# A change to a kernel

A Trainium2 kernel in raw Bass. Each change is traced through the code before it is run; then its result is given, and at the end why.

## The inputs

From the reference program:

~~~python
D_MODEL = 2048
BATCH = 1
SEQ = 256
DEPTH = 1
GMLP_CHUNK = 128
GMLP_GROUPS = 4
GMLP_GROUP_DIM = 128
GMLP_WIDTH = GMLP_GROUPS * GMLP_GROUP_DIM
DN_HEADS = 8
DN_HEAD_DIM = 128
DN_WIDTH = DN_HEADS * DN_HEAD_DIM
DN_CONV = 4
DN_CHUNK = 64
XA_HEADS = 4
XA_HEAD_DIM = 128
XA_WIDTH = XA_HEADS * XA_HEAD_DIM
N_MEM = 256
MIX_WIDTH = GMLP_WIDTH + DN_WIDTH + XA_WIDTH
EPS = 1e-6
SEG_WIDTHS = (GMLP_WIDTH, GMLP_WIDTH, GMLP_WIDTH,
              DN_WIDTH, DN_WIDTH, DN_WIDTH, DN_WIDTH, DN_HEADS, DN_HEADS,
              XA_WIDTH, XA_WIDTH)
IN_WIDTH = sum(SEG_WIDTHS)
SPLIT_POINTS = tuple(sum(SEG_WIDTHS[:i + 1]) for i in range(len(SEG_WIDTHS) - 1))
CHUNK = 64
Q_BLOCK = 2 * CHUNK
HEAD_DIM = 128
SB_HEADS = 8
FOX_HEADS = 8
SB_WIDTH = SB_HEADS * HEAD_DIM
FOX_WIDTH = FOX_HEADS * HEAD_DIM
IN_SPLITS = [SB_WIDTH, SB_WIDTH, SB_WIDTH,
             FOX_WIDTH, FOX_WIDTH, FOX_WIDTH,
             FOX_HEADS,
             D_MODEL, D_MODEL]
PEER_HEADS = 8
def setup_inputs(seed=0):
    out = dict(first_inputs(seed))
    for name, value in second_inputs(seed + 1).items():
        if name != "x":
            out[name + "_2"] = value
    return out
def setup_inputs(seed=0):
    import zlib
    import numpy as np
    out = dict(_drawn_inputs(seed))
    spreads = {}
    factors = {'mem_norm_g': 4.917,
     'norm_mix_gain_2': 2.681,
     'norm_final_gain_2': 7.358,
     'norm_ffn_gain_2': 4.768}
    for name, (base, spread) in spreads.items():
        noise = np.random.default_rng([zlib.crc32(name.encode()), seed]).standard_normal(out[name].shape)
        drawn = base * np.exp(spread * noise) if base else spread * noise
        out[name] = __import__('jax').numpy.asarray(drawn.astype(out[name].dtype))
    for name, factor in factors.items():
        out[name] = (out[name] * factor).astype(out[name].dtype)
    return out
~~~

## The kernel

This version passes the check below. Parts that the changes do not touch are left out, as marked.

~~~python
import concourse.bass as bass
from concourse import mybir
from concourse.alu_op_type import AluOpType as ALU
from contextlib import ExitStack
F32 = mybir.dt.float32
F32R = mybir.dt.float32r
U32 = mybir.dt.uint32
ACT = mybir.ActivationFunctionType
AX = mybir.AxisListType.X
P = 128
D = 2048
KT = D // P
S = 256
TT = S // P
EPS = 1e-6
SCALE = float(P) ** -0.5
NEG_INF = -1e30
DN_HEADS = 8
HEADS = 8
XA_HEADS = 4
GROUPS = 4
CHUNK = 64
CHUNKS = S // CHUNK
LEVELS = 6
TAPS = 4
TOPK = 16
RING = 4
HALF = KT // 2
ONEHOTS = 16
GATE_GROUPS = (1, 1, 2) * 4
KV_UNITS, IN_UNITS, OUT_UNITS, IN2_UNITS, BR_UNITS = 8, 52, KT, 80, KT // 2 * 2
EXPERT_CHUNKS = 8
CHUNK_UNITS = 2 * KT
U_KV = 0
U_IN = U_KV + KV_UNITS
U_OUT = U_IN + IN_UNITS
U_IN2 = U_OUT + OUT_UNITS
U_BR = U_IN2 + IN2_UNITS
U_OUT2 = U_BR + BR_UNITS
U_Q = U_OUT2 + OUT_UNITS
U_EXP = U_Q + OUT_UNITS
U_END = U_EXP + EXPERT_CHUNKS * CHUNK_UNITS
AHEAD = 3
IDENT, ONES, TRI_LE, TRI_LT, TRI_GT, C64_LE, C64_GT, IOTA, LEVEL0 = range(9)
NCONST = LEVEL0 + LEVELS
G_MEM, G_LN, G_FINAL, G_MIX, G_FFN, G_OUT = range(6)
def shape_constants():
    import numpy as np
    a, b = np.arange(P)[:, None], np.arange(P)[None, :]
    same = (a // CHUNK) == (b // CHUNK)
    rows = [a == b, a >= 0 * b, a <= b, a < b, a > b, same & (a <= b), same & (a > b), 0 * a + b]
    for lev in range(LEVELS):
        s = 1 << lev
        rows.append((a // (2 * s) == b // (2 * s)) & (a // s < b // s))
    return np.ascontiguousarray(np.stack([(r + 0 * b).astype(np.float32) for r in rows], 1))
def expert_order():
    order = [("up", e) for e in range(AHEAD)] + [("down", 0)]
    for e in range(AHEAD, EXPERT_CHUNKS):
        order += [("up", e), ("down", e - AHEAD + 1)]
    return order + [("down", e) for e in range(EXPERT_CHUNKS - AHEAD + 1, EXPERT_CHUNKS)]
ORDER = expert_order()
def first_unit(kind, e):
    return U_EXP + KT * ORDER.index((kind, e))
class Chain:
    def __init__(self, eng, sem):
        self.eng, self.sem, self.n, self.steps = eng, sem, 0, 0
    def __call__(self, ins):
        ins.then_inc(self.sem, 1)
        self.n = self.n + 1
        self.steps += 1
        self.eng.wait_ge(self.sem, self.n)
    def loop(self, start, end, per, body):
        base, s0 = self.n, self.steps
        with self.eng.Fori(start, end) as i:
            self.n = i * per + (base - start * per)
            body(i)
        assert self.steps - s0 == per, (self.steps - s0, per)
        self.n = base + (end - start) * per
def program(nc, ap, out, g_dram):
    ctx = ExitStack()
    with ctx:
        base = [16512]
        def at(name, shape, off, dt=F32):
            return nc.alloc_sbuf_tensor_at(name, shape, dt, offset=off)
        def take(nbytes):
            off = base[0]
            base[0] += (nbytes + 31) // 32 * 32
            assert base[0] <= 229344, base[0]
            return off
        def sem(name):
            return ctx.enter_context(nc.semaphore(name))
        K = 1024
        raw = at("raw", [P, RING, KT, P], take(32 * K))
        whi = at("whi", [P, 4, HALF, P], take(16 * K), F32R)
        wlo = at("wlo", [P, 4, HALF, P], take(16 * K), F32R)
        X = at("X", [P, KT, S], take(16 * K))
        o_T = take(16 * K)
        T16 = at("T16", [P, KT, S], o_T)
        o_hi, o_lo = take(16 * K), take(16 * K)
        xhi = at("xhi", [P, KT, S], o_hi, F32R)
        xlo = at("xlo", [P, KT, S], o_lo, F32R)
        cst = at("cst", [P, NCONST, P], take(NCONST * 512))
        gains = at("gains", [P, 6, KT], take(6 * KT * 4))
        cw = at("cw", [P, 24, TAPS], take(24 * TAPS * 4))
        wab_hi = at("wab_hi", [P, KT, 24], take(KT * 24 * 4), F32R)
        wab_lo = at("wab_lo", [P, KT, 24], take(KT * 24 * 4), F32R)
        small = at("small", [P, 48], take(192))
        rstd = at("rstd", [P, S], take(S * 4))
        o_A = base[0]
        A = lambda k: o_A + int(k * K)
        def c(n):
            return cst[:, n, :]
# ... lines 113 to 195 left out
        tlf = at("tlf", [P, 8, TOPK], A(61.5))
        gs = at("gs", [P, 8], A(62))
        rest = at("rest", [P, 2 * P], A(63))
        sel = at("sel", [P, 3, S], A(64.25))
        oh1 = at("oh1", [P, ONEHOTS, P], A(48))
        oh2 = at("oh2", [P, ONEHOTS, P], A(56))
        gst = at("gst", [P, 2, P, 16], A(32))
        offs = (o_T, A(0), A(16))
        hidden = [at(f"hidden{n}", [P, KT, S], o) for n, o in enumerate(offs)]
        hid_lower = [at(f"hid_lower{n}", [P, KT, S], o, F32R) for n, o in enumerate(offs)]
        hid_upper = at("hid_upper", [P, KT, S], A(32), F32R)
        gch = at("gch", [P, 16, KT, 16], A(48))
        banks = ctx.enter_context(nc.psum_tensor("banks", [P, 8, 512], F32))
        unit_ps = banks[:, 0:2, :]
        ps = banks[:, 2:8, :]
        psf = ps.rearrange("p b n -> p (b n)")
        ps_a = banks[:, 4:8, :].rearrange("p b n -> p (b n)")
        ps_b = banks[:, 0:4, :].rearrange("p b n -> p (b n)")
        raw_in = [sem(f"raw_in{r}") for r in range(RING)]
        hi_ready, lo_ready, pe_half = sem("hi_ready"), sem("lo_ready"), sem("pe_half")
        evac = [sem("evac0"), sem("evac1")]
        v_chain, a_chain = sem("v_chain"), sem("a_chain")
        cst_in, x_ld, ws_ld, sk_ld, out_st = (sem(n) for n in ("cst_in", "x_ld", "ws_ld", "sk_ld", "out_st"))
        mem_ld = [sem(f"mem_ld{q}") for q in range(4)]
        norm_sq, norm_sum, norm_std = (sem(n) for n in ("norm_sq", "norm_sum", "norm_std"))
        lin_src, lin_hi, lin_lo, lin_lo2 = sem("lin_src"), sem("lin_hi"), sem("lin_lo"), sem("lin_lo2")
        conv_y, conv_used = sem("conv_y"), sem("conv_used")
        signals = {}
        def sg(name):
            if name not in signals:
                signals[name] = sem(name)
            return signals[name]
        def gated(e):
            up = hid_upper if e < EXPERT_CHUNKS - 2 else (xhi, xlo)[e % 2]
            return up, hid_lower[e % 3]
        GH = HEADS // 2
        SCORES = GH * 3 * P
        at_banks = (ps_a, ps_b)
        za_g = [za[:].rearrange("p h n -> p (h n)")[:, g * SCORES:(g + 1) * SCORES] for g in range(2)]
        zb_g = [zb[:].rearrange("p h n -> p (h n)")[:, g * SCORES:(g + 1) * SCORES] for g in range(2)]
        def pq(g):
            two = banks[:, 6:8, :] if g % 2 == 0 else banks[:, 0:2, :]
            return two[:, 0, :], two[:, 1, :]
        block = ctx.enter_context(nc.Block())
        @block.sync
        def _(sp):
            for q in range(4):
                sp.dma_start(mem_in[:, 4 * q:4 * q + 4, :], ap["mem"][:, 4 * q:4 * q + 4, :]).then_inc(mem_ld[q], 16)
            sp.dma_start(cst[:], ap["consts"]).then_inc(cst_in, 16)
            sp.dma_start(gains[:], ap["gains"]).then_inc(cst_in, 16)
            sp.dma_start(cw[:], ap["conv"]).then_inc(cst_in, 16)
            sp.dma_start(wab[:], ap["w_abf"]).then_inc(cst_in, 16)
            sp.dma_start(small[:, 0:1], ap["dn_g"]).then_inc(cst_in, 16)
            sp.dma_start(small[:, 1:9], ap["gmlp_ln"]).then_inc(cst_in, 16)
            sp.dma_start(small[:, 16:48], ap["head_rows"]).then_inc(cst_in, 16)
            sp.dma_start(X[:], ap["x"]).then_inc(x_ld, 16)
            def load(src, u0, i, j):
                lead = i * 8 + (2 * (u0 + j) - 6)
                if not (isinstance(lead, int) and lead <= 0):
                    sp.wait_ge(lo_ready, lead)
                n = i * RING + j
                sp.dma_start(raw[:, j, :, :].rearrange("p k m -> p (k m)"),
                             src[bass.ds(n, 1)].rearrange("a p n -> p (a n)")).then_inc(raw_in[j], 16)
            def stream(src, n, u0, first=0):
                with sp.Fori(first, n // RING) as i:
                    for j in range(RING):
                        load(src, u0, i, j)
            for i in range(KV_UNITS // RING):
                for j in range(RING):
                    load(ap["w_kv"], U_KV, i, j)
            stream(ap["w_in"], 28, U_IN)
            sp.wait_ge(sg("xa_out"), 1)
            sp.dma_start(wst[:], ap["ws"]).then_inc(ws_ld, 16)
            sp.dma_start(bs_row[:], ap["bs"]).then_inc(ws_ld, 16)
            stream(ap["w_in"], IN_UNITS, U_IN, 28 // RING)
            for j in range(RING):
                load(ap["w_out"], U_OUT, 0, j)
            stream(ap["w_out"], OUT_UNITS, U_OUT, 1)
            stream(ap["w_in2"], IN2_UNITS, U_IN2)
            stream(ap["w_br"], BR_UNITS, U_BR)
            stream(ap["w_out2"], OUT_UNITS, U_OUT2)
            sp.wait_ge(lin_lo2, 2 * 6)
            sp.dma_start(skt[:], ap["sub_keys"]).then_inc(sk_ld, 16)
            stream(ap["w_q"], OUT_UNITS, U_Q)
            stream(ap["w_exp"], EXPERT_CHUNKS * CHUNK_UNITS, U_EXP)
        @block.gpsimd
        def _(pool):
            def lower(u0, u1):
                with pool.Fori(u0 // RING, u1 // RING) as i:
                    for j in range(RING):
                        for h in range(2):
                            s = (2 * j + h) % 4
                            pool.wait_ge(hi_ready, i * 8 + (2 * j + h + 1))
                            pool.tensor_tensor(wlo[:, s, :, :], raw[:, j, h * HALF:(h + 1) * HALF, :],
                                               whi[:, s, :, :].bitcast(F32), ALU.subtract).then_inc(lo_ready, 1)
            lower(0, U_OUT)
            pool.wait_ge(sg("exp_row"), 1)
            pool.wait_ge(sg("qk"), 1)
            pool.tensor_tensor(qkv[:, 0:8, :], qkv[:, 0:8, :], expr[:], ALU.mult).then_inc(sg("q_decayed"), 1)
            lower(U_OUT, U_END)
        @block.scalar
        def _(act):
            step = Chain(act, a_chain)
            def conv_unit(i, u0, d):
                j = d % RING
                act.wait_ge(raw_in[j], i * 16 + 16 * ((u0 + d) // RING + 1))
                for h in range(2):
                    lead = i * 8 + (2 * (u0 + d) + h - 3)
                    if not (isinstance(i, int) and lead <= 0):
                        act.wait_ge(pe_half, lead)
                    act.activation(whi[:, (2 * j + h) % 4, :, :], raw[:, j, h * HALF:(h + 1) * HALF, :],
                                   ACT.Copy).then_inc(hi_ready, 1)
            def segment(u0, n, body=None, first=False, after=None):
                def run(i):
                    for j in range(RING):
                        if u0 + j + 1 < U_END or not isinstance(i, int):
                            conv_unit(i, u0, j + 1)
                        if body:
                            body(i, j, u0)
                        if after and j in after:
                            after[j]()
                if after is not None:
                    assert n == RING
                    return run(0)
                if first:
                    run(0)
                with act.Fori(1 if first else 0, n // RING) as i:
                    run(i)
            def into(dst, func):
                def body(i, j, u0):
                    act.wait_ge(pe_half, i * 8 + (2 * (u0 + j) + 2))
                    act.activation(dst[:, bass.ds(i * RING + j, 1), :], unit_ps[:, j % 2:j % 2 + 1, 0:S], func
                                   ).then_inc(evac[j % 2], 1)
                return body
            def wait_units(u):
                act.wait_ge(evac[0], u // 2)
                act.wait_ge(evac[1], u // 2)
            def norm_squares(n, src, ready):
                for q in range(4):
                    act.wait_ge(*ready[q])
                    act.activation(T16[:, 4 * q:4 * q + 4, :], src[:, 4 * q:4 * q + 4, :], ACT.Square).then_inc(norm_sq, 1)
            def residual_segment(n, u0):
                segment(u0, 8)
                for q in range(4):
                    act.wait_ge(evac[0], (u0 + 4 * q + 4) // 2)
                    act.wait_ge(evac[1], (u0 + 4 * q + 4) // 2)
                    act.activation(T16[:, 4 * q:4 * q + 4, :], X[:, 4 * q:4 * q + 4, :], ACT.Square).then_inc(norm_sq, 1)
                    if q < 1 or (q < 2 and u0 + KT < U_END):
                        segment(u0 + 8 + 4 * q, 4)
                    elif q == 1:
                        segment(u0 + 12, 4, after={})
            def rsqrt_of(dst, sums, n):
                step(act.activation(dst, sums, ACT.Ln, scale=1.0 / n, bias=eps))
                return act.activation(dst, dst, ACT.Exp, scale=-0.5)
            def norm_root(n):
                act.wait_ge(norm_sum, n + 1)
                if n == 0:
                    act.wait_ge(sg("eps_set"), 1)
                rsqrt_of(rstd[:], psf[:, 0:S], D).then_inc(norm_std, 1)
            def upper(ready, src=T16):
                for q in range(4):
                    act.wait_ge(*ready[q])
                    act.activation(xhi[:, 4 * q:4 * q + 4, :], src[:, 4 * q:4 * q + 4, :], ACT.Copy).then_inc(lin_hi, 1)
# ... lines 359 to 388 left out
            def centred_squares():
                act.wait_ge(sg("ln_centred"), 1)
                act.activation(vsq[:], gv[:], ACT.Square).then_inc(sg("ln_sq"), 1)
            segment(U_IN + 24, 4, into(mixed[:, 8:12, :], ACT.Silu), after={1: centred_squares})
            def exp_sums():
                act.wait_ge(sg("gcol_in"), 1)
                act.activation(ecol[:], gcol[:], ACT.Exp).then_inc(sg("ecol"), 1)
            def layer_std():
                act.wait_ge(sg("ln_sqsum"), 1)
                rsqrt_of(rstd[:], psf[:, 1536:1536 + S], GROUPS * P).then_inc(sg("ln_std"), 1)
            def head_squares(w):
                if w == 0:
                    act.wait_ge(sg("sgu"), 1)
                act.activation(qk_sq[:], qkv[:, 8 * w:8 * w + 8, :], ACT.Square).then_inc(sg("qk_sq"), 1)
            def head_norms(w):
                act.wait_ge(sg("qk_ss"), w + 1)
                if w:
                    act.wait_ge(sg("qk_scaled"), w)
                rsqrt_of(qk_rs[:].rearrange("p h n -> p (h n)"), ps_a, 1).then_inc(sg("qk_rs"), 1)
            def conv_quad(i, after={}):
                for j in range(RING):
                    conv_unit(i, U_IN + 28, j + 1)
                    if i or j:
                        act.wait_ge(conv_y, i * 4 + j)
                        act.activation(qkv[:, bass.ds(i * RING + (j - 1), 1), :], ycv[:, (j + 1) % 2:(j + 1) % 2 + 1, :], ACT.Silu
                                       ).then_inc(conv_used, 1)
                    if j in after:
                        after[j]()
# ... lines 417 to 472 left out
            for g in range(2):
                act.wait_ge(sg("fx_max"), g + 1)
                for n in range(2 * GH):
                    src = za_g[g][:, n * P:(n + 1) * P] if n < GH else za_g[g][:, GH * P + (n - GH) * S:GH * P + (n - GH + 1) * S]
                    col = slice(2 * GH * g + n, 2 * GH * g + n + 1)
                    act.activation(src, src, ACT.Exp, bias=nfx[:, col], accum_out=rfx[:, col]).then_inc(sg("fx_exp"), 1)
            for g in range(2):
                act.wait_ge(sg("fx_pt_mm"), g + 1)
# ... lines 481 to 488 left out
            def gather(g16):
                b = g16 % 2
                if g16 >= 2:
                    act.wait_ge(sg(f"gate_store{b}"), g16 // 2 * 16)
                for q in range(4):
                    act.wait_ge(sg("gate_mm"), g16 * 16 + (4 * q + 4))
                    act.activation(gst[:, b, :, 4 * q:4 * q + 4].rearrange("p e t -> p t e"),
                                   ps[:, q, :].rearrange("p (t e) -> p t e", t=4), ACT.Copy).then_inc(sg("gate_out"), 1)
                act.wait_ge(sg("gate_out"), g16 * 4 + 4)
                act.dma_start(g_dram[g16],
                              gst[:, b, :, :].rearrange("p e t -> p (e t)")).then_inc(sg(f"gate_store{b}"), 16)
            def load_gates(e):
                if e:
                    act.wait_ge(sg("gates_used"), 4 * e)
                else:
                    for b in range(2):
                        act.wait_ge(sg(f"gate_store{b}"), 8 * 16)
                act.dma_start(gch[:], g_dram[:, :, e * (KT * 16):(e + 1) * (KT * 16)].rearrange("g p n -> p g n")
                              ).then_inc(sg("gate_in"), 16)
            def exp_gates():
                act.wait_ge(sg("gate_arg"), 1)
                g3 = picks[:, :, 2, :]
                act.activation(g3, g3, ACT.Exp).then_inc(sg("gate_exp"), 1)
# ... lines 512 to 553 left out
        def _(dve):
            step = Chain(dve, v_chain)
            def norm(n, src, gain, dst, low=None, done=None):
                dve.wait_ge(norm_std, n + 1)
                for k in range(KT):
                    ins = dve.scalar_tensor_tensor(dst[:, k, :], src[:, k, :], gains[:, gain, k:k + 1], rstd[:],
                                                   ALU.mult, ALU.mult)
                    if k % 4 == 3:
                        ins.then_inc(lin_src if done is None else done, 1)
                    if done is None and k == 11:
                        lower_half(low, 0)
                if done is None:
                    lower_half(low, 1)
            def lower_half(n, half, src=T16):
                for q in (2 * half, 2 * half + 1):
                    dve.wait_ge(lin_hi, 4 * n + q + 1)
                    dve.tensor_tensor(xlo[:, 4 * q:4 * q + 4, :], src[:, 4 * q:4 * q + 4, :],
                                      xhi[:, 4 * q:4 * q + 4, :].bitcast(F32), ALU.subtract).then_inc((lin_lo, lin_lo2)[half], 1)
            def lower(n, src=T16):
                lower_half(n, 0, src)
                lower_half(n, 1, src)
            def segment(u0, n, body):
                with dve.Fori(0, n // RING) as i:
                    for j in range(RING):
                        dve.wait_ge(pe_half, i * 8 + (2 * (u0 + j) + 2))
                        body(i, j).then_inc(evac[j % 2], 1)
            def blk(t, i, j):
                return t[:, bass.ds(i * RING + j, 1), :]
            def into(dst, scale=None):
                def body(i, j):
                    src = unit_ps[:, j % 2:j % 2 + 1, 0:S]
                    if scale is None:
                        return dve.tensor_copy(blk(dst, i, j), src)
                    return dve.tensor_scalar(blk(dst, i, j), src, scale, None, ALU.mult)
                return body
            def add_to_x(i, j):
                return dve.tensor_tensor(blk(X, i, j), unit_ps[:, j % 2:j % 2 + 1, 0:S], blk(X, i, j), ALU.add)
            dve.memset(stage[:], 0.0).then_inc(sg("stage_zero"), 1)
            dve.wait_ge(cst_in, 16 * 7)
            dve.wait_ge(sg("wab_hi"), 1)
            dve.tensor_tensor(wab_lo[:], wab[:], wab_hi[:].bitcast(F32), ALU.subtract).then_inc(sg("wab_lo"), 1)
            dve.memset(eps, EPS).then_inc(sg("eps_set"), 1)
            for q in range(4):
                dve.wait_ge(mem_ld[q], 16)
            norm(0, mem_in, G_MEM, T16, 0)
            segment(U_KV, 4, into(mk))
            segment(U_KV + 4, 4, into(mvf))
            dve.wait_ge(evac[0], KV_UNITS // 2)
            dve.wait_ge(evac[1], KV_UNITS // 2)
            dve.wait_ge(x_ld, 16)
            dve.wait_ge(sg("mv_t"), 1)
# ... lines 605 to 610 left out
            dve.tensor_tensor(gbt[:].rearrange("p a b h -> p a (b h)"), psf[:, S:S + 32].rearrange("p (a n) -> p a n", a=TT),
                              ab_bias.unsqueeze(1).broadcast_to([P, TT, 16]), ALU.add).then_inc(sg("ab_in"), 1)
            f3 = lambda t: t[:].rearrange("p a n -> p (a n)")
            sc4 = psf[:, 1024:3072].rearrange("p (n m) -> p n m", m=S)
# ... lines 615 to 638 left out
            def conv(i):
                for j in range(RING):
                    s = stage[:, j % 2, :]
                    w = lambda k: cw[:, bass.ds(i * RING + j, 1), k:k + 1].rearrange("p a k -> p (a k)")
                    y = ycv[:, j % 2, :]
                    dve.wait_ge(pe_half, i * 8 + (2 * (U_IN + 28 + j) + 2))
                    dve.tensor_copy(s[:, TAPS - 1:], unit_ps[:, j % 2, 0:S]).then_inc(evac[j % 2], 1)
                    dve.wait_ge(evac[j % 2], i * 2 + ((U_IN + 28) // 2 + j // 2 + 1))
                    if j >= 2 or i:
                        dve.wait_ge(conv_used, i * 4 + (j - 1))
# ... lines 649 to 655 left out
            def scale_heads(w):
                t = qkv[:, 8 * w:8 * w + 8, :]
                dve.wait_ge(sg("qk_rs"), w + 1)
                dve.scalar_tensor_tensor(t, qk_rs[:], (SCALE, 1.0)[w], t, ALU.mult, ALU.mult).then_inc(sg("qk_scaled"), 1)
# ... lines 660 to 684 left out
            for h in range(8):
                for t in range(TT):
                    dve.tensor_scalar(dec[:, 2 * h + t, :], ps_a[:, h * S + t * P:h * S + (t + 1) * P],
                                      gcol[:, t, 0, h:h + 1], 0.0, ALU.subtract, ALU.min).then_inc(sg("dec_arg"), 1)
            dve.wait_ge(sg("k_t"), 1)
            for t in range(TT):
# ... lines 691 to 710 left out
            def level(lev, last=False):
                if not last:
                    for g in range(4):
                        m = cst[:, bass.ds(lev + (LEVEL0 + 1), 1), :].broadcast_to([P, 4, P])
                        dve.wait_ge(sg("inv_x"), lev * 4 + (g - 3))
                        dve.tensor_tensor(four(dec, g), four(at_, g), m, ALU.mult).then_inc(sg("inv_a"), 1)
                for g in range(4):
                    dve.wait_ge(sg("inv_pq"), lev * 4 + (g - 3))
                    step(dve.tensor_tensor(flat4(pt, g), flat4(pt, g), pq(g)[0], ALU.subtract))
                    dve.tensor_tensor(flat4(qt, g), flat4(qt, g), pq(g)[1], ALU.subtract).then_inc(sg("inv_upd"), 1)
            step.loop(1, LEVELS - 1, 4, level)
            level(LEVELS - 1, last=True)
            def finish(cch):
                cols = slice(cch * CHUNK, (cch + 1) * CHUNK)
                o, gate = odn[:, :, cols], mixed[:, 4:12, cols]
                dve.wait_ge(sg("odn_rs"), cch + 1)
                step(dve.scalar_tensor_tensor(o, o, small[:, 0:1], odn_rs[:, :, cols], ALU.mult, ALU.mult))
                dve.tensor_tensor(gate, gate, o, ALU.mult).then_inc(sg("mixed_done"), 1)
# ... lines 729 to 788 left out
            def keep_values(g, moved, kept):
                dve.wait_ge(moved, g + 1)
                dve.tensor_copy(values(g), at_banks[g][:, 0:GH * S]).then_inc(kept, 1)
# ... lines 792 to 825 left out
            with dve.Fori(0, BR_UNITS // 2) as i:
                ga = sga[:, bass.ds(i * 2, 2), :].rearrange("p a n -> p (a n)")
                gb = sgb[:, bass.ds(i * 2, 2), :].rearrange("p a n -> p (a n)")
                dve.wait_ge(pe_half, i * 4 + (2 * U_BR + 2))
                dve.tensor_tensor(ga, unit_ps[:, 0, :], ga, ALU.mult).then_inc(evac[0], 1)
                dve.wait_ge(pe_half, i * 4 + (2 * U_BR + 4))
                dve.tensor_tensor(gb, unit_ps[:, 1, :], gb, ALU.mult).then_inc(evac[1], 1)
                dve.wait_ge(evac[1], i + (U_BR // 2 + 1))
                dve.tensor_tensor(ga, ga, gb, ALU.add).then_inc(sg("merged"), 1)
            lower(5, sga)
            segment(U_OUT2, OUT_UNITS, add_to_x)
            norm(4, X, G_FFN, T16, 6)
            dve.wait_ge(lin_lo2, 14)
            segment(U_Q, OUT_UNITS, into(T16))
            def top16(vals, idx, src):
                work = rest[:, 0:src.shape[-1]]
                step(dve.max(vals[:, 0:8], src))
                step(dve.max_index(idx[:, 0:8], vals[:, 0:8], src))
                step(dve.match_replace(work, vals[:, 0:8], src, -3.0e38))
                step(dve.max(vals[:, 8:16], work))
                step(dve.max_index(idx[:, 8:16], vals[:, 8:16], work))
# ... lines 847 to 892 left out
            def onehots(g16):
                for b8 in range(0, ONEHOTS, 8):
                    if not isinstance(g16, int):
                        dve.wait_ge(sg("gate_mm"), g16 * ONEHOTS + (b8 + 8 - ONEHOTS))
                    row = sel[:, 1:2, bass.ds(g16 * ONEHOTS + b8, 8)].rearrange("p a n -> p (a n)")
                    dve.tensor_tensor(oh2[:, b8:b8 + 8, :], c(IOTA).unsqueeze(1).broadcast_to([P, 8, P]),
                                      row.unsqueeze(2).broadcast_to([P, 8, P]), ALU.is_equal).then_inc(sg("oh2"), 1)
                    for b in range(b8, b8 + 8):
                        col = lambda a: sel[:, a, bass.ds(g16 * ONEHOTS + b, 1)]
                        dve.tensor_scalar(oh1[:, b, :], c(IOTA), col(0), col(2), ALU.is_equal, ALU.mult).then_inc(sg("oh"), 1)
# ... lines 903 to 905 left out
            def gate_quarter(e, q):
                upper, lower_ = gated(e)
                if q == 0:
                    u = first_unit("up", e)
                    dve.wait_ge(evac[0], (u + KT) // 2)
                    dve.wait_ge(evac[1], (u + KT) // 2)
                    dve.wait_ge(sg("gate_in"), 16 * (e + 1))
                    if e >= EXPERT_CHUNKS - 2:
                        dve.wait_ge(pe_half, 2 * (first_unit("up", EXPERT_CHUNKS - 1) + KT))
                    elif e:
                        dve.wait_ge(pe_half, 2 * (first_unit("down", e - 1) + KT))
                ks = slice(4 * q, 4 * q + 4)
                h = hidden[e % 3][:, ks, :]
                h4 = h.rearrange("p a (g n) -> p a g n", g=16)
                dve.tensor_tensor(h4, h4, gch[:, :, ks, :].rearrange("p g a n -> p a g n"), ALU.mult).then_inc(sg("gates_used"), 1)
                dve.wait_ge(sg("gates_used"), 4 * e + q + 1)
                step(dve.tensor_copy(upper[:, ks, :], h))
                dve.tensor_tensor(lower_[:, ks, :], h, upper[:, ks, :].bitcast(F32), ALU.subtract).then_inc(sg("hid_lo"), 1)
            for e in range(EXPERT_CHUNKS):
                u0 = first_unit("down", e)
                if e < EXPERT_CHUNKS - 2:
                    for q in range(4):
                        gate_quarter(e, q)
                if e < EXPERT_CHUNKS - 3 or e == EXPERT_CHUNKS - 1:
                    segment(u0, KT, add_to_x)
                else:
                    for q in range(4):
                        gate_quarter(e + 1, q)
                        for j in range(4):
                            dve.wait_ge(pe_half, 2 * (u0 + 4 * q + j) + 2)
                            add_to_x(q, j).then_inc(evac[j % 2], 1)
            norm(5, X, G_OUT, T16, done=sg("result"))
        @block.tensor
        def _(pe):
            def mm(o, lhsT, rhs, start=True, stop=True, **k):
                return nc.tensor.matmul(o, lhsT, rhs, start=start, stop=stop, **k)
            def unit_body(u, j, hi, lo, par, paired=False, ready=None):
                s0 = (2 * j) % 4
                o = unit_ps[:, j % 2, :]
                if not (isinstance(par, int) and par == 0):
                    pe.wait_ge(evac[j % 2], par)
                for h in range(2):
                    if ready is not None and h == 0 and (j == 0 or paired):
                        pe.wait_ge((lin_lo, lin_lo2)[j], 2 * ready + 2)
                    if ready is not None and h == 1 and j == 0 and not paired:
                        pe.wait_ge(lin_lo2, 2 * ready + 2)
                    pe.wait_ge(lo_ready, u * 2 + (2 * j + h + 1))
                    for k in range(HALF):
                        if paired:
                            x = k + HALF * (j % 2)
                            oo, first, last = o[:, h * S:(h + 1) * S], k == 0, k == HALF - 1
                        else:
                            x = h * HALF + k
                            oo, first, last = o[:, 0:S], h == 0 and k == 0, h == 1 and k == HALF - 1
                        a, b = whi[:, s0 + h, k, :], wlo[:, s0 + h, k, :]
                        mm(oo, a, hi[:, x, :], start=first, stop=False)
                        mm(oo, a, lo[:, x, :], start=False, stop=False)
                        z = mm(oo, b, hi[:, x, :], start=False, stop=last)
                    z.then_inc(pe_half, 1)
            def segment(u0, n, paired=False, hi=xhi, lo=xlo, ready=None):
                first = int(ready is not None)
                for j in range(2 * first):
                    unit_body(u0, j, hi, lo, u0 // 2, paired, ready)
                with pe.Fori(first, n // 2) as i:
                    for j in range(2):
                        unit_body(i * 2 + u0, j, hi, lo, i + u0 // 2, paired)
            def norm_sums(n, quarters=range(4)):
                for q in quarters:
                    pe.wait_ge(norm_sq, 4 * n + q + 1)
                    for k in range(4 * q, 4 * q + 4):
                        z = mm(psf[:, 0:S], ones, T16[:, k, :], k == 0, k == KT - 1)
                if q == 3:
                    z.then_inc(norm_sum, 1)
            def residual_segment(n, u0, hi=xhi, lo=xlo, ready=None):
                segment(u0, 12, False, hi, lo, ready)
                norm_sums(n, (0, 1))
                segment(u0 + 12, 4, False, hi, lo)
                norm_sums(n, (2, 3))
            def tr(o, i, idn=None):
                return nc.tensor.transpose(o, i, ident if idn is None else idn)
            pe.wait_ge(cst_in, 16 * 7)
            norm_sums(0)
            segment(U_KV, KV_UNITS, ready=0)
            pe.wait_ge(evac[0], KV_UNITS // 2)
            pe.wait_ge(evac[1], KV_UNITS // 2)
            for t in range(TT):
                for h in range(XA_HEADS):
                    z = tr(psf[:, 1024 + (t * 4 + h) * P:1024 + (t * 4 + h + 1) * P], mvf[:, h, t * P:(t + 1) * P])
            z.then_inc(sg("mv_t"), 1)
            norm_sums(1)
            def narrow(col, n, done):
                for k in range(KT):
                    mm(psf[0:n, 0:S], wab_hi[:, k, col:col + n], xhi[:, k, :], k == 0, False)
                    mm(psf[0:n, 0:S], wab_hi[:, k, col:col + n], xlo[:, k, :], False, False)
                    z = mm(psf[0:n, 0:S], wab_lo[:, k, col:col + n], xhi[:, k, :], False, k == KT - 1)
                z.then_inc(done, 1)
            def by_token(rows, n, done):
                for t in range(TT):
                    z = tr(psf[:, S + t * n:S + (t + 1) * n], rows[:, t * P:(t + 1) * P], ident[0:n, 0:n])
                z.then_inc(done, 1)
            segment(U_IN, 4, ready=1)
            pe.wait_ge(sg("wab_lo"), 1)
            narrow(0, 16, sg("ab_mm"))
            segment(U_IN + 4, 4)
            pe.wait_ge(sg("ab_row"), 1)
            by_token(ab16, 16, sg("ab_t"))
            pe.wait_ge(sg("kv_done"), 1)
            pe.wait_ge(evac[0], U_IN // 2 + 2)
            pe.wait_ge(evac[1], U_IN // 2 + 2)
            for h in range(XA_HEADS):
                for t in range(TT):
# ... lines 1017 to 1033 left out
            z.then_inc(sg("xa_out"), 1)
            pe.wait_ge(evac[0], (U_IN + 20) // 2)
            pe.wait_ge(evac[1], (U_IN + 20) // 2)
            for g in range(GROUPS):
                z = mm(psf[:, 1024:1024 + S], ones, gv[:, g, :], g == 0, g == GROUPS - 1)
# ... lines 1039 to 1069 left out
            def head_sums(w):
                pe.wait_ge(sg("qk_sq"), w + 1)
                for h in range(8):
                    z = mm(ps_a[:, h * S:(h + 1) * S], ones, qk_sq[:, h, :])
                z.then_inc(sg("qk_ss"), 1)
# ... lines 1075 to 1080 left out
            segment(U_IN + 48, 4)
            def rows(dst, src, done):
                for h in range(8):
                    z = mm(dst[:, h * S:(h + 1) * S], ident[0:8, h:h + 1].to_broadcast([8, P]), src[:, :])
                z.then_inc(done, 1)
            pe.wait_ge(sg("gcol_in"), 1)
            pe.wait_ge(sg("qk_rs"), 2)
            rows(ps_a, gc8, sg("row_bc"))
            pe.wait_ge(evac[0], U_OUT // 2)
            pe.wait_ge(evac[1], U_OUT // 2)
            pe.wait_ge(sg("qk_scaled"), 2)
            for n in range(16):
# ... lines 1093 to 1140 left out
            def out_sums(cch):
                pe.wait_ge(sg("odn_sq"), cch + 1)
                if cch:
                    pe.wait_ge(sg("odn_rs"), cch)
                mm(ps[:, 5, :], ones, odn_sq[:, :, cch * CHUNK:(cch + 1) * CHUNK]).then_inc(sg("odn_ss"), 1)
# ... lines 1146 to 1170 left out
                z.then_inc(sg("o_mm"), 1)
            out_sums(CHUNKS - 1)
            residual_segment(2, U_OUT, ready=2)
            norm_sums(3)
            segment(U_IN2, 16, ready=3)
            narrow(16, 8, sg("f_mm"))
            segment(U_IN2 + 16, 16)
            pe.wait_ge(sg("f_row"), 1)
            by_token(f8, 8, sg("f_t"))
            segment(U_IN2 + 32, 16)
            pe.wait_ge(sg("f_col"), 1)
            mm(psf[0:8, 1024:1024 + P], fcol[:, 0, :], c(TRI_LE))
            mm(psf[0:8, 1024 + P:1024 + S], fcol[:, 0, :], ones, True, False)
            mm(psf[0:8, 1024 + P:1024 + S], fcol[:, 1, :], c(TRI_LE), False, True).then_inc(sg("cumf_mm"), 1)
            segment(U_IN2 + 48, 32)
            def wait_units(u):
                pe.wait_ge(evac[0], u // 2)
                pe.wait_ge(evac[1], u // 2)
            wait_units(U_BR)
            pe.wait_ge(sg("cumf"), 1)
            def values_by_token(v, g, done):
                for n in range(2 * GH):
                    z = tr(at_banks[g][:, n * P:(n + 1) * P], v[:, GH * g + n // 2, (n % 2) * P:(n % 2 + 1) * P])
                z.then_inc(done, 1)
            def weighted_values(g, done):
                w = zb_g[g]
                for h in range(GH):
                    o = at_banks[g][:, (GH + h) * S:(GH + h + 1) * S]
                    mm(o, vtk[:, GH * g + h, 0, :], w[:, h * S:(h + 1) * S], True, False)
                    z = mm(o[:, P:S], vtk[:, GH * g + h, 1, :], w[:, GH * S + h * P:GH * S + (h + 1) * P], False, True)
                z.then_inc(done, 1)
# ... lines 1202 to 1219 left out
            def logits(g):
                pe.wait_ge(sg("sb_vt"), g + 1)
                for h in range(GH):
                    pick = ident[0:8, GH * g + h:GH * g + h + 1]
                    b = at_banks[g]
                    for t, o, n in ((0, b[:, h * P:(h + 1) * P], P), (1, b[:, GH * P + h * S:GH * P + (h + 1) * S], S)):
                        sl = slice(t * P, (t + 1) * P)
                        mm(o, qb[:, GH * g + h, sl], kb[:, GH * g + h, 0:n], True, False)
                        mm(o, cf8[:, sl], pick.to_broadcast([8, n]), False, False)
                        z = mm(o, pick.to_broadcast([8, P]), ft8[:, 0:n], False, True)
                z.then_inc(sg("fx_logits"), 1)
# ... lines 1231 to 1244 left out
                z.then_inc(sg("fx_pt_mm"), 1)
            for g in range(2):
                pe.wait_ge(sg("fx_pt"), g + 1)
                values_by_token(vb2, g, sg("fx_vt_mm"))
            for g in range(2):
                pe.wait_ge(sg("fx_vt"), g + 1)
                weighted_values(g, sg("fx_out"))
            segment(U_BR, BR_UNITS, paired=True, ready=4)
            residual_segment(4, U_OUT2, ready=5)
            segment(U_Q, OUT_UNITS, ready=6)
            wait_units(U_EXP)
            pe.wait_ge(sk_ld, 16)
            for n in range(8):
                if n >= 6:
                    pe.wait_ge(sg("key_out"), n - 5)
                for b in range(4):
                    t, hp = n // 4, 4 * (n % 4) + b
                    z = mm(ps[:, n % 6, b * P:(b + 1) * P], T16[:, hp, t * P:(t + 1) * P], skt[:, hp, :])
                z.then_inc(sg("key_scores"), 1)
            def transpose_picks():
                pe.wait_ge(sg("picked"), TT)
                for t in range(TT):
                    for a in range(3):
                        z = tr(psf[:, 2048 + (4 * t + a) * P:2048 + (4 * t + a + 1) * P], picks[:, t, a, :])
                z.then_inc(sg("picks_t"), 1)
            def gates(g16):
                for q in range(4):
                    if g16:
                        pe.wait_ge(sg("gate_out"), g16 * 4 + (q - 3))
                    if q % 2 == 0:
                        pe.wait_ge(sg("oh2"), g16 * 2 + (q // 2 + 1))
                    for b in range(4 * q, 4 * q + 4):
                        pe.wait_ge(sg("oh"), g16 * 16 + (b + 1))
                        mm(ps[:, q, (b % 4) * P:(b % 4 + 1) * P], oh2[:, b, :], oh1[:, b, :]).then_inc(sg("gate_mm"), 1)
            for kind, e in ORDER:
# ... lines 1280 to 1285 left out
                        for _ in range(groups):
                            gates(g16)
                            g16 += 1
                    segment(u0 + 12, 4)
                elif kind == "up":
                    segment(u0, KT)
                else:
                    pe.wait_ge(sg("hid_lo"), 4 * e + 4)
                    if e < EXPERT_CHUNKS - 1:
                        segment(u0, KT, False, *gated(e))
                    else:
                        residual_segment(5, u0, *gated(e))
def kernel(**inputs):
    import numpy as np
    import concourse.bacc as bacc
    from concourse.bass_utils import run_bass_kernel_spmd
    def units(w):
        k, n = w.shape
        return w.reshape(k // P, P, n // P, P).transpose(2, 1, 0, 3).reshape(n // P, P, k)
    def features(x):
        return x.T.reshape(KT, P, S).transpose(1, 0, 2)
    def column(v):
        return v.reshape(-1, P).T
    x = {k: np.asarray(v) for k, v in inputs.items()}
    w = x["w_in"][0]
    cuts = np.cumsum([0, 512, 512, 512, 1024, 1024, 1024, 1024, 8, 8, 512, 512])
    seg = lambda i: w[:, cuts[i]:cuts[i + 1]]
    u, v, z, dq, dk, dv, dz, da, db, cq, cz = (seg(i) for i in range(11))
    w2 = x["w_in_2"][0]
    cuts2 = np.cumsum([0] + [1024] * 6 + [8, 2048, 2048])
    qa, ka, va, qb, kb, vb, fl, ga, gb = (w2[:, cuts2[i]:cuts2[i + 1]] for i in range(9))
    br = np.stack([x["w_branch_a_2"][0], x["w_branch_b_2"][0]])
    br = br.reshape(2, KT // 2, P, KT // 2, 2, P).transpose(3, 0, 2, 4, 1, 5).reshape(BR_UNITS, P, D)
    up = units(x["expert_u_2"][0].T).reshape(EXPERT_CHUNKS, KT, P, D)
    down = x["expert_v_2"][0].reshape(EXPERT_CHUNKS, KT, P, KT, P).transpose(0, 3, 2, 1, 4).reshape(EXPERT_CHUNKS, KT, P, D)
    small = np.stack([x["dn_dt_bias"][0], np.zeros(8, np.float32), x["dn_a_log"][0], x["b_forget_2"][0]])
    arrays = {
        "mem": features(x["mem"][0]),
        "x": features(x["x"][0]),
        "consts": shape_constants(),
        "gains": np.stack([column(x[n].reshape(-1)) for n in
                           ("mem_norm_g", "ln_g", "final_g", "norm_mix_gain_2", "norm_ffn_gain_2", "norm_final_gain_2")], 1),
        "conv": x["conv_w"][0].reshape(TAPS, 24, P).transpose(2, 1, 0),
        "w_abf": np.concatenate([da, db, fl], 1).reshape(KT, P, 24).transpose(1, 0, 2),
        "head_rows": np.broadcast_to(small.reshape(1, 32), (P, 32)),
        "dn_g": x["dn_norm_g"][0].reshape(P, 1),
        "gmlp_ln": np.concatenate([column(x["gmlp_ln_g"][0]), column(x["gmlp_ln_b"][0])], 1),
        "ws": x["gmlp_ws"][0].transpose(2, 0, 1),
        "bs": x["gmlp_bs"][0].reshape(1, GROUPS * P),
        "sub_keys": x["sub_keys_2"][0].reshape(16, P, P).transpose(2, 0, 1),
        "w_kv": units(x["w_mem_kv"][0]),
        "w_in": units(np.concatenate([cq, cz, z, u, v, dz, dq, dk, dv], 1)),
        "w_out": units(x["w_out"][0]),
        "w_in2": units(np.concatenate([ga, gb, qa, ka, va, qb, kb, vb], 1)),
        "w_br": br,
        "w_out2": units(x["w_out_2"][0]),
        "w_q": units(x["w_query_2"][0]),
        "w_exp": np.concatenate([(up if kind == "up" else down)[e] for kind, e in ORDER]),
    }
    arrays = {k: np.ascontiguousarray(v) for k, v in arrays.items()}
    nc = bacc.Bacc("TRN2", target_bir_lowering=False, num_devices=1)
    ap = {k: nc.dram_tensor(f"in_{k}", v.shape, mybir.dt.from_np(v.dtype), kind="ExternalInput").ap() for k, v in arrays.items()}
    out = nc.dram_tensor("out", (P, KT, S), F32, kind="ExternalOutput").ap()
    g_dram = nc.dram_tensor("gates", (16, P, P * 16), F32, kind="Internal").ap()
    program(nc, ap, out, g_dram)
    r = run_bass_kernel_spmd(nc, [{f"in_{k}": v for k, v in arrays.items()}], core_ids=[0])
    y = r.results[0]["out"]
    return y.transpose(2, 1, 0).reshape(1, S, D)
~~~

## The check

Each version is built for the chip and then run in the instruction-level simulator with its race detector on. The run must end, and the outputs must be finite and agree with the reference within bounds. A version can fail by a data race, a semaphore race, a deadlock, NaN or inf, wrong values, a read of memory that it has not written, or a refusal by the build. The simulator fills memory that was never written with NaN and refuses most reads of bytes that still belong to an earlier tile.

## Change 1, to the kernel above

~~~diff
--- before.py
+++ after.py
@@ -205,6 +205,12 @@
         hid_lower = [at(f"hid_lower{n}", [P, KT, S], o, F32R) for n, o in enumerate(offs)]
         hid_upper = at("hid_upper", [P, KT, S], A(32), F32R)
         gch = at("gch", [P, 16, KT, 16], A(48))
+        span = at("span", [P, (A(48) - o_T) // 4], o_T, F32R)
+        row = (A(48) - o_T) // 4
+        def pair(o_a, o_b):
+            step_ = (o_b - o_a) // 4
+            return lambda k: bass.AP(span, (o_a - o_T) // 4 + k * S, [[row, P], [step_, 2], [1, S]])
+        x_pair = pair(o_hi, o_lo)
         banks = ctx.enter_context(nc.psum_tensor("banks", [P, 8, 512], F32))
         unit_ps = banks[:, 0:2, :]
         ps = banks[:, 2:8, :]
@@ -219,6 +225,7 @@
         mem_ld = [sem(f"mem_ld{q}") for q in range(4)]
         norm_sq, norm_sum, norm_std = (sem(n) for n in ("norm_sq", "norm_sum", "norm_std"))
         lin_src, lin_hi, lin_lo, lin_lo2 = sem("lin_src"), sem("lin_hi"), sem("lin_lo"), sem("lin_lo2")
+        first_half = sem("first_half")
         conv_y, conv_used = sem("conv_y"), sem("conv_used")
         signals = {}
         def sg(name):
@@ -228,6 +235,8 @@
         def gated(e):
             up = hid_upper if e < EXPERT_CHUNKS - 2 else (xhi, xlo)[e % 2]
             return up, hid_lower[e % 3]
+        def gated_pair(e):
+            return pair(offs[e % 3], A(32) if e < EXPERT_CHUNKS - 2 else (o_hi, o_lo)[e % 2])
         GH = HEADS // 2
         SCORES = GH * 3 * P
         at_banks = (ps_a, ps_b)
@@ -572,22 +581,28 @@
             def lower(n, src=T16):
                 lower_half(n, 0, src)
                 lower_half(n, 1, src)
+            summed = [0]
             def segment(u0, n, body):
                 with dve.Fori(0, n // RING) as i:
                     for j in range(RING):
                         dve.wait_ge(pe_half, i * 8 + (2 * (u0 + j) + 2))
-                        body(i, j).then_inc(evac[j % 2], 1)
+                        body(i, j, unit_ps[:, j % 2:j % 2 + 1, 0:S], 0).then_inc(first_half, 1)
+                        dve.wait_ge(first_half, i * RING + (summed[0] + j + 1))
+                        body(i, j, unit_ps[:, j % 2:j % 2 + 1, S:2 * S], 1).then_inc(evac[j % 2], 1)
+                summed[0] += n
             def blk(t, i, j):
                 return t[:, bass.ds(i * RING + j, 1), :]
             def into(dst, scale=None):
-                def body(i, j):
-                    src = unit_ps[:, j % 2:j % 2 + 1, 0:S]
+                def body(i, j, src, half):
+                    o = blk(dst, i, j)
+                    if half:
+                        return dve.scalar_tensor_tensor(o, src, 1.0 if scale is None else scale, o, ALU.mult, ALU.add)
                     if scale is None:
-                        return dve.tensor_copy(blk(dst, i, j), src)
-                    return dve.tensor_scalar(blk(dst, i, j), src, scale, None, ALU.mult)
+                        return dve.tensor_copy(o, src)
+                    return dve.tensor_scalar(o, src, scale, None, ALU.mult)
                 return body
-            def add_to_x(i, j):
-                return dve.tensor_tensor(blk(X, i, j), unit_ps[:, j % 2:j % 2 + 1, 0:S], blk(X, i, j), ALU.add)
+            def add_to_x(i, j, src, half):
+                return dve.tensor_tensor(blk(X, i, j), src, blk(X, i, j), ALU.add)
             dve.memset(stage[:], 0.0).then_inc(sg("stage_zero"), 1)
             dve.wait_ge(cst_in, 16 * 7)
             dve.wait_ge(sg("wab_hi"), 1)
@@ -933,13 +948,16 @@
                         gate_quarter(e + 1, q)
                         for j in range(4):
                             dve.wait_ge(pe_half, 2 * (u0 + 4 * q + j) + 2)
-                            add_to_x(q, j).then_inc(evac[j % 2], 1)
+                            add_to_x(q, j, unit_ps[:, j % 2:j % 2 + 1, 0:S], 0).then_inc(first_half, 1)
+                            summed[0] += 1
+                            dve.wait_ge(first_half, summed[0])
+                            add_to_x(q, j, unit_ps[:, j % 2:j % 2 + 1, S:2 * S], 1).then_inc(evac[j % 2], 1)
             norm(5, X, G_OUT, T16, done=sg("result"))
         @block.tensor
         def _(pe):
             def mm(o, lhsT, rhs, start=True, stop=True, **k):
                 return nc.tensor.matmul(o, lhsT, rhs, start=start, stop=stop, **k)
-            def unit_body(u, j, hi, lo, par, paired=False, ready=None):
+            def unit_body(u, j, hi, lo, par, paired=False, ready=None, both=None):
                 s0 = (2 * j) % 4
                 o = unit_ps[:, j % 2, :]
                 if not (isinstance(par, int) and par == 0):
@@ -958,17 +976,21 @@
                             x = h * HALF + k
                             oo, first, last = o[:, 0:S], h == 0 and k == 0, h == 1 and k == HALF - 1
                         a, b = whi[:, s0 + h, k, :], wlo[:, s0 + h, k, :]
+                        if both:
+                            mm(o.rearrange("p (a n) -> p a n", a=2), a, both(x), start=first, stop=False)
+                            z = mm(oo, b, hi[:, x, :], start=False, stop=last)
+                            continue
                         mm(oo, a, hi[:, x, :], start=first, stop=False)
                         mm(oo, a, lo[:, x, :], start=False, stop=False)
                         z = mm(oo, b, hi[:, x, :], start=False, stop=last)
                     z.then_inc(pe_half, 1)
-            def segment(u0, n, paired=False, hi=xhi, lo=xlo, ready=None):
+            def segment(u0, n, paired=False, hi=xhi, lo=xlo, ready=None, both=None):
                 first = int(ready is not None)
                 for j in range(2 * first):
-                    unit_body(u0, j, hi, lo, u0 // 2, paired, ready)
+                    unit_body(u0, j, hi, lo, u0 // 2, paired, ready, both)
                 with pe.Fori(first, n // 2) as i:
                     for j in range(2):
-                        unit_body(i * 2 + u0, j, hi, lo, i + u0 // 2, paired)
+                        unit_body(i * 2 + u0, j, hi, lo, i + u0 // 2, paired, None, both)
             def norm_sums(n, quarters=range(4)):
                 for q in quarters:
                     pe.wait_ge(norm_sq, 4 * n + q + 1)
@@ -976,16 +998,16 @@
                         z = mm(psf[:, 0:S], ones, T16[:, k, :], k == 0, k == KT - 1)
                 if q == 3:
                     z.then_inc(norm_sum, 1)
-            def residual_segment(n, u0, hi=xhi, lo=xlo, ready=None):
-                segment(u0, 12, False, hi, lo, ready)
+            def residual_segment(n, u0, hi=xhi, lo=xlo, ready=None, both=x_pair):
+                segment(u0, 12, False, hi, lo, ready, both)
                 norm_sums(n, (0, 1))
-                segment(u0 + 12, 4, False, hi, lo)
+                segment(u0 + 12, 4, False, hi, lo, None, both)
                 norm_sums(n, (2, 3))
             def tr(o, i, idn=None):
                 return nc.tensor.transpose(o, i, ident if idn is None else idn)
             pe.wait_ge(cst_in, 16 * 7)
             norm_sums(0)
-            segment(U_KV, KV_UNITS, ready=0)
+            segment(U_KV, KV_UNITS, ready=0, both=x_pair)
             pe.wait_ge(evac[0], KV_UNITS // 2)
             pe.wait_ge(evac[1], KV_UNITS // 2)
             for t in range(TT):
@@ -1003,7 +1025,7 @@
                 for t in range(TT):
                     z = tr(psf[:, S + t * n:S + (t + 1) * n], rows[:, t * P:(t + 1) * P], ident[0:n, 0:n])
                 z.then_inc(done, 1)
-            segment(U_IN, 4, ready=1)
+            segment(U_IN, 4, ready=1, both=x_pair)
             pe.wait_ge(sg("wab_lo"), 1)
             narrow(0, 16, sg("ab_mm"))
             segment(U_IN + 4, 4)
@@ -1177,12 +1199,12 @@
             segment(U_IN2 + 16, 16)
             pe.wait_ge(sg("f_row"), 1)
             by_token(f8, 8, sg("f_t"))
-            segment(U_IN2 + 32, 16)
+            segment(U_IN2 + 32, 16, both=x_pair)
             pe.wait_ge(sg("f_col"), 1)
             mm(psf[0:8, 1024:1024 + P], fcol[:, 0, :], c(TRI_LE))
             mm(psf[0:8, 1024 + P:1024 + S], fcol[:, 0, :], ones, True, False)
             mm(psf[0:8, 1024 + P:1024 + S], fcol[:, 1, :], c(TRI_LE), False, True).then_inc(sg("cumf_mm"), 1)
-            segment(U_IN2 + 48, 32)
+            segment(U_IN2 + 48, 32, both=x_pair)
             def wait_units(u):
                 pe.wait_ge(evac[0], u // 2)
                 pe.wait_ge(evac[1], u // 2)
@@ -1251,7 +1273,7 @@
                 weighted_values(g, sg("fx_out"))
             segment(U_BR, BR_UNITS, paired=True, ready=4)
             residual_segment(4, U_OUT2, ready=5)
-            segment(U_Q, OUT_UNITS, ready=6)
+            segment(U_Q, OUT_UNITS, ready=6, both=x_pair)
             wait_units(U_EXP)
             pe.wait_ge(sk_ld, 16)
             for n in range(8):
@@ -1292,9 +1314,9 @@
                 else:
                     pe.wait_ge(sg("hid_lo"), 4 * e + 4)
                     if e < EXPERT_CHUNKS - 1:
-                        segment(u0, KT, False, *gated(e))
+                        segment(u0, KT, False, *gated(e), both=gated_pair(e))
                     else:
-                        residual_segment(5, u0, *gated(e))
+                        residual_segment(5, u0, *gated(e), both=gated_pair(e))
 def kernel(**inputs):
     import numpy as np
     import concourse.bacc as bacc
~~~

### Trace

1. The hunks in order.
- Layout: `span`, an F32R tensor from `o_T` to `A(48)` with `row` elements per partition; `pair(o_a, o_b)` gives `[[row, P], [step_, 2], [1, S]]`; `x_pair` covers xhi and xlo.
- Semaphore `first_half`; `gated_pair(e)` covers `offs[e % 3]` and the upper buffer.
- DVE `segment`: two bodies per unit, on columns 0:S and S:2S of bank j % 2, with a wait on `first_half` between them. `into` and `add_to_x` take `src, half`.
- DVE hand-written expert loop: the same two steps.
- PE `unit_body`: with `both`, one 512-column matmul replaces two of 256, and `b` × hi still goes to 0:S.
- PE `segment` and `residual_segment` pass `both`. It is used at U_KV (8), U_IN (4), U_IN2+32 (16), U_IN2+48 (32), U_Q, and the down chunks. The default `x_pair` covers U_OUT and U_OUT2.

2. Geometry of `span`. After `o_T` come T16, xhi and xlo at 16384 bytes each (49152). Then cst 7168, gains 384, cw 384, wab_hi and wab_lo 1536 each, small 192, rstd 1024: 12224 in all. So A(0) = o_T + 61376 and A(48) = o_T + 110528. `row` = 27632 elements. Dim 0 steps exactly `row`, which is what the Trainium skill's SBUF page requires of dim 0. The later step moves along the same partition and stays inside `span`'s row, so nothing leaves the tensor. No space is added, since `span` overlays existing bytes.

3. Each pair's step.
- x_pair: 16384/4 = 4096, start 4096 + k·256; the last element for k=15 is 4096+3840+4096+255 = 12287, the end of xlo.
- e=0, 3: o_T to A(32), 94144/4 = 23536, below the 16-bit limit of 32768.
- e=1, 4: 8192. e=2, 5: 4096.
- e=6: lower o_T, upper o_hi, 4096.
- e=7: lower A(0), upper `(o_hi, o_lo)[1]` = o_lo, (32768 − 61376)/4 = −7152.

Is a negative step legal? The Trainium skill's SBUF page records backward steps of one row read correctly by VectorE. It does not say so for the PE's moving operand. The lowest element, 15344 − 7152 = 8192, is inside the tensor. Whether the builder accepts the sign is not settled by printed lines; it remains a residual risk.

4. Do the slots match `gated(e)`? `hi` is upper, `lo` is lower. The pair is (lower, upper), so columns 0:S get a·lower + b·upper and S:2S get a·upper. For x_pair, 0:S gets a·hi + b·hi and S:2S gets a·lo. In either order the two halves sum to the old three products. The swap is harmless because DVE adds both halves.

5. PSUM bits. Unit u, h=0, k=0: the paired matmul has `start=True` over all 512 columns, clears bank j % 2 and overwrites it. `b` × hi adds to 0:S. For k=1..7 and h=1, start is False, so both halves accumulate over 16 k. h=1, k=7: `stop=True` only on 0:S. Can S:2S be read without a stop? The PSUM page says `last_mm` behaves as 0. `weighted_values` already leaves columns 0:P of `o` without one, since its stop is on `o[:, P:S]`. The output is 512 fp32, exactly one bank, and moving N=512 is the limit. M = 128 covers all quadrants.

6. Does every two-half evacuation meet a `both` segment? If DVE `segment` ran on an unpaired unit, it would add stale columns S:2S.
- KV: `into(mk)`, `into(mvf)`, 8 units, both.
- U_IN: cq 4 units, both; the next are gated or activation outputs (`into(mixed..., ACT.Silu)` is the printed ACT form for dz); conv reads 0:S only with its own code.
- U_IN2: ga and gb are 32 units, not both; qa to vb are 48 units = 16+32, both.
- U_BR: paired, with its own DVE loop over the whole bank.
- U_OUT2, U_Q: both. Down: both. Up: not both, evacuated outside the printed DVE expert loop.

The evacuators of cz, z, u, v, ga, gb, up and U_OUT are in left-out lines. Nothing printed contradicts the split.

7. Counting `first_half`. KV first segment: summed=0, one trip i=0, waits 1, 2, 3, 4 after the matching increments; summed=4. Second: waits 5..8. U_Q, 16 units: i=3, j=3 waits base+16. Manual loop, e=5 and 6: each unit increments, `summed[0] += 1`, and waits on exactly that total; 32 in all. The next segment for e=7 starts at the carried total. Only DVE increments it, and each wait needs every earlier increment, so no other increment can meet it and no value is short.

8. DVE hazards. The second body reads `o`, just written by the first. The Vector page says queue order does not protect a same-engine read after write, and the wait on `first_half` supplies the completion. `into` half 1: scale·src + o, one PSUM input and one SBUF input, legal. With the scale given, both halves are scaled. `add_to_x` adds both halves to X.

9. Bank release. `evac[j % 2]` is raised by the second body, after the first has completed through its wait. PE's `pe.wait_ge(evac[j % 2], par)` therefore still covers both reads. One evac per unit remains, so `u // 2` totals are unchanged. Consumers of mk, T16 or X that wait on evac see the final sum. ACT's squares of X in `residual_segment` wait for evac (u0+4q+4)/2, still after the second add.

10. Operand readiness on PE. The paired matmul at h=0 reads xhi and xlo blocks 0..7, behind `lin_lo` ≥ 2·ready+2; h=1 reads blocks 8..15 behind `lin_lo2`. j=1 starts after both. Down chunks wait `hid_lo` ≥ 4e+4, and each lower write follows its upper copy through `step`. The set of bytes read per k is the old set, and the last read is no later than the old `z`, so releases by `pe_half` hold. For e=7, upper is xlo, last read by e=5 or earlier linears; the e=6 and 7 guard waits for the final up chunk.

11. Who writes `span`? Nobody under that name; the bytes are written as xhi, xlo, hid_upper and hid_lower, all F32R by ACT or DVE. If checks go by bytes, each element is written and ordered by step 10. A check by name, or a detector using the whole interval between two blocks, could object; no printed line shows either.

12. Names. `row` in `onehots` is local there. `step_` does not touch `step`. `z` comes from the `b` matmul before `continue`, so `z.then_inc(pe_half, 1)` follows the last matmul; MATMULs complete in program order per the Trainium skill's TensorE page, so it covers the pair too. `residual_segment(5, u0, *gated(e), both=...)` binds hi and lo correctly.

13. Weighing. No certain fault was found. The riskiest access is the moving operand of `gated_pair(7)` through `span`, with step −7152; its bytes are closed by `pe.wait_ge(sg("hid_lo"), 4 * e + 4)`, while its acceptance by the build is the open point. Next is the aliasing name. The forecast is a pass, with refusal by the build as the main alternative.

Verdict before the run: it passes the check (chance of passing: 78 in 100).

### Result

The version read memory that it had not written, or went out of bounds.

~~~text
RuntimeError: Attempt to read data for sbuf tensor span_158 (id: 115) accessed memory that's potentially conflicting with
  - xhi_54 (line 84, 
~~~

## Trying a fix

The message names the reader, `span_158` (id 115), and an owner of the bytes, `xhi_54` (line 84); it is cut there. Step 11 left this open. ACT's `upper` and DVE's `lower_half` write those bytes as `xhi` and `xlo`; the first `both=x_pair` matmul, in `U_KV`, reads them through `span`, which nothing writes. The `span = at(...)` line set it off. The wide reads need both halves to belong to one tensor. `hid_lower` and `hid_upper`, read through `gated_pair`, repeat the slip. Making all four views of `span` at unchanged offsets mends every producer at once. Ownership already moves by part of a tensor: `gate_quarter` reads later blocks of `hidden` after `hid_lower` has overwritten earlier ones, so `cst` inside `span` can keep its own bytes.

~~~diff
--- before.py
+++ after.py
@@ -98,6 +98,4 @@
         T16 = at("T16", [P, KT, S], o_T)
         o_hi, o_lo = take(16 * K), take(16 * K)
-        xhi = at("xhi", [P, KT, S], o_hi, F32R)
-        xlo = at("xlo", [P, KT, S], o_lo, F32R)
         cst = at("cst", [P, NCONST, P], take(NCONST * 512))
         gains = at("gains", [P, 6, KT], take(6 * KT * 4))
@@ -109,4 +107,9 @@
         o_A = base[0]
         A = lambda k: o_A + int(k * K)
+        span = at("span", [P, (A(48) - o_T) // 4], o_T, F32R)
+        def span_at(o):
+            first = (o - o_T) // 4
+            return span[:, first:first + KT * S].rearrange("p (k n) -> p k n", n=S)
+        xhi, xlo = span_at(o_hi), span_at(o_lo)
         def c(n):
             return cst[:, n, :]
@@ -203,8 +206,7 @@
         offs = (o_T, A(0), A(16))
         hidden = [at(f"hidden{n}", [P, KT, S], o) for n, o in enumerate(offs)]
-        hid_lower = [at(f"hid_lower{n}", [P, KT, S], o, F32R) for n, o in enumerate(offs)]
-        hid_upper = at("hid_upper", [P, KT, S], A(32), F32R)
+        hid_lower = [span_at(o) for o in offs]
+        hid_upper = span_at(A(32))
         gch = at("gch", [P, 16, KT, 16], A(48))
-        span = at("span", [P, (A(48) - o_T) // 4], o_T, F32R)
         row = (A(48) - o_T) // 4
         def pair(o_a, o_b):
~~~

Every producer of a paired operand now writes through `span`, the tensor the paired matmul reads, so the ownership complaint should go. Addresses, element type, waits and the space total stay the same. The risks are a detector that takes the whole interval between two distant blocks, as in `gated_pair(0)`, the negative step of `gated_pair(7)`, which the run had not reached, and a left-out use of `xhi` that needs a tensor rather than a view. A pass is likelier. Chance of passing: 77 in 100.

The patched version passed the check.

The run confirms that writes and reads through one tensor satisfy the check, with the distant pairs and the step of −7152 also run. It keeps the whole change, but its addresses, values and waits stay as they were: it quiets the check while the program does the same.

## Why change 1 failed

The deciding rule comes from the check's text and the message: most reads must use the tensor that last wrote the bytes. Before the change, the matmuls read `xhi`, `xlo`, `hid_upper` and `hid_lower` under the names that ACT and DVE wrote. The printed lines show no missing wait: `lin_lo`, `lin_lo2` and `hid_lo` order the bytes. Neither version is shown run on a chip.

The trace in hindsight. Step 11 found the spot: "Nobody under that name". It cleared the read only if checks go by bytes, and of a check by name or by interval it said "no printed line shows either". The check's own text does point to ownership: it refuses most reads of bytes that still belong to an earlier tile. The change itself brought in `span`, so no left-out line can write it either. The interval is no obstacle: in the patched version `gated_pair(0)` still steps across `cst`, and it passed.

Step 13 ranked the negative step above the name, as a possible build refusal. The failing version stopped at a data read, so the build had accepted the step. The patched version keeps the step and passed, so it runs in the simulator too.

Step 10 is wrong in one place: "last read by e=5 or earlier linears" is false for `xlo`, because `gated(5)` uses `hid_upper`. Its last earlier reader is the final up chunk, which the `pe_half` guard covers. The arithmetic of the pairs (27632 elements, 12287, 23536, −7152) recounts correctly.

To carry over. When a change reads raw-Bass SBUF bytes through a new overlapping tensor, see that the last write to each byte before the read went through that same tensor or a view of it. Correct addresses and semaphores alone do not satisfy this simulator's ownership check.
